# A change to a kernel

A Trainium2 kernel in Tile. Each change is traced through the code before it is run; then its result is given, and at the end why.

## The inputs

From the reference program:

~~~python
D_MODEL = 1024
BATCH = 1
SEQ = 256
DEPTH = 1
D_MIX = D_MODEL
ATTN_WIDTH = D_MIX // 2
CONV_WIDTH = D_MIX - ATTN_WIDTH
N_HEADS = 8
HEAD_DIM = ATTN_WIDTH // N_HEADS
CONV_KERNEL = 31
MOBA_BLOCK = 256
MOBA_TOPK = 3
Q_CHUNK = 64
ROPE_THETA = 10000.0
D_FF = -(-8 * D_MODEL // (3 * 256)) * 256
EPS = 1e-6
D_IN = 3 * ATTN_WIDTH + 2 * CONV_WIDTH
kernel_name = "hymba_conformer_moba_swiglu"
_drawn_inputs = setup_inputs
def setup_inputs(seed: int = 0) -> dict:
    key = jax.random.key(seed)
    ks = jax.random.split(key, 16)
    f32 = jnp.float32
    L = DEPTH
    def nrm(k, shape, scale):
        return jax.random.normal(k, shape, f32) * scale
    return {
        "x": jax.random.normal(ks[0], (BATCH, SEQ, D_MODEL), f32),
        "norm1_g": 1.0 + nrm(ks[1], (L, D_MODEL), 0.02),
        "w_in": nrm(ks[2], (L, D_MODEL, D_IN), D_MODEL ** -0.5),
        "glu_b": nrm(ks[3], (L, 2 * CONV_WIDTH), 0.02),
        "q_norm_g": 1.0 + nrm(ks[4], (L, HEAD_DIM), 0.02),
        "k_norm_g": 1.0 + nrm(ks[5], (L, HEAD_DIM), 0.02),
        "dw_w": nrm(ks[6], (L, CONV_KERNEL, CONV_WIDTH), CONV_KERNEL ** -0.5),
        "dw_b": nrm(ks[7], (L, CONV_WIDTH), 0.02),
        "conv_ln_g": 1.0 + nrm(ks[8], (L, CONV_WIDTH), 0.02),
        "conv_ln_b": nrm(ks[9], (L, CONV_WIDTH), 0.02),
        "w_out": nrm(ks[10], (L, D_MIX, D_MODEL), D_MIX ** -0.5),
        "norm2_g": 1.0 + nrm(ks[11], (L, D_MODEL), 0.02),
        "w_gate": nrm(ks[12], (L, D_MODEL, D_FF), D_MODEL ** -0.5),
        "w_up": nrm(ks[13], (L, D_MODEL, D_FF), D_MODEL ** -0.5),
        "w_down": nrm(ks[14], (L, D_FF, D_MODEL), D_FF ** -0.5),
    }
def setup_inputs(seed=0):
    import zlib
    import numpy as np
    out = dict(_drawn_inputs(seed))
    spreads = {}
    factors = {'norm1_g': 4.977,
     'glu_b': 6.43,
     'q_norm_g': 8.0,
     'k_norm_g': 8.0,
     'dw_b': 9.299,
     'conv_ln_g': 19.186,
     'conv_ln_b': 19.161,
     'norm2_g': 4.096}
    for name, (base, spread) in spreads.items():
        noise = np.random.default_rng([zlib.crc32(name.encode()), seed]).standard_normal(out[name].shape)
        drawn = base * np.exp(spread * noise) if base else spread * noise
        out[name] = __import__('jax').numpy.asarray(drawn.astype(out[name].dtype))
    for name, factor in factors.items():
        out[name] = (out[name] * factor).astype(out[name].dtype)
    return out
~~~

## The kernel

This version passes the check below.

~~~python
from contextlib import ExitStack
import numpy as np
import concourse.bass as bass
import concourse.tile as tile
from concourse import mybir
F32 = mybir.dt.float32
F32R = mybir.dt.float32r
I32 = mybir.dt.int32
BF16 = mybir.dt.bfloat16
AF = mybir.ActivationFunctionType
ALU = mybir.AluOpType
AX = mybir.AxisListType
P = 128
D = 1024
T = 256
NT = T // P
KT = D // P
W = 512
H = 8
HD = 64
FF = 2816
NF = FF // P
TAPS = 31
EPS = 1e-6
L = 288
NB = 47
BW = 2048
PIECE = 1024
R3 = 69
WARM = 18
RAW = 4
WGT = 7
LEAD = 4
HEAD_EXP = 1
HF_WAIT = 3
LN_WAIT = 2
NORM_WAIT = 3
CG_STEP = 6
SQ_STEP = 10
SPECTRA = 21
PW_GAP = 3
K_GAP = 2
Q_GAP = 2
QT_WAIT = 2
KT_WAIT = 3
S_WAIT = 4
GLU0_WAIT = 3
L1 = 8
L2 = 28
L3 = 34
W_FIRST = 1
SWAP = 31
SS_WAIT = 4
RES_WAIT = 0
TURN_WAIT = 2
EVICT = 1
LAST = 4
SUMS_WAIT = 6
WIDTHS = (W, W, W, T, W, W)
STARTS = (0, 512, 1024, 1536, 1792, 2304)
STAGES = ((0,), (1, 2), (3,), (4, 5))
def _halves(c):
    if c:
        return [(z, kh, half) for z in range(2) for kh in range(2) for half in range(2)]
    return [(z, kh, half) for kh in range(2) for z in range(2) for half in range(2)]
def _plan():
    base = 14
    block = {}
    for c, width in enumerate(WIDTHS):
        for z in range(2 if width == W else 1):
            for kh in range(2):
                block[c, z, kh] = base
                base += 1
    loads = [(i, "raw") for i in range(2, 14)]
    plain = lambda i: [(i, a, None, "load") for a in range(2)]
    sources = [p for i in range(14) for p in plain(i)]
    for stage in STAGES:
        second = [(block[stage[-1], z, kh], half) for z, kh, half in _halves(stage[-1])
                  if (stage[-1], z, kh) in block]
        second_pieces = [(i, half, None, "low" if len(stage) == 2 and j % 4 == 1 else "load")
                         for j, (i, half) in enumerate(second)]
        second_loads = [(i, "raw") for i, half in second if half == 0]
        if len(stage) == 1:
            loads += second_loads
            sources += second_pieces
            continue
        b11, b21, b12, b22 = (block[stage[0], z, kh] for z in range(2) for kh in range(2))
        loads += [(b11, "big_h"), (b12, "big_l"), (b21, "raw"), second_loads[0], (b22, "side")] + second_loads[1:]
        both = [(0, 1) for _ in range(7)]
        todo = [(b11, None, None), (b21, None, "load"), (b11, b12, (b12, b22)), (b22, None, None),
                (b11, b22, (b11, b21)), (b12, None, None), (b11, None, None)]
        for j in range(8):
            if j < 7:
                i, add, then = todo[j]
                sources += [(i, a, add, then) for a in range(2)]
            sources.append(second_pieces[j])
    for i in range(base, NB):
        loads.append((i, "raw"))
        sources += plain(i)
    return loads, sources
def _round12(a):
    i = np.ascontiguousarray(a, np.float32).view(np.uint32).astype(np.uint64)
    i = (i + 0x7FF + ((i >> 12) & 1)) & ~np.uint64(0xFFF)
    return i.astype(np.uint32).view(np.float32)
def _parts(a):
    hi = _round12(a)
    return np.stack([hi, a - hi], 1)
def _constants():
    t = np.arange(T)[:, None]
    f = np.arange(L // 2 + 1)[None, :]
    ang = 2 * np.pi * ((t * f) % L) / L
    c, s = np.cos(ang), np.sin(ang)
    alpha = np.where((f == 0) | (f == L // 2), 1.0, 2.0) / L
    fwd = np.concatenate([c[:, :P], -s[:, :P], c[:, P:], -s[:, P:], c[:, P:], -s[:, P:]], 1)
    fwd = _parts(fwd.astype(np.float32).reshape(NT, P, 324).transpose(1, 0, 2))
    ir, ii = (alpha * c).T, (-alpha * s).T
    inv = np.zeros((3, P, T))
    inv[0], inv[1] = ir[:P], ii[:P]
    inv[2, :R3] = np.concatenate([ir[P:], -ir[P:], ii[P:], ii[P:], np.ones((1, T))], 0)
    inv = _parts(inv.astype(np.float32).transpose(1, 0, 2))
    lag = (TAPS - 1 - np.arange(TAPS))[:, None]
    ang = 2 * np.pi * ((lag * f) % L) / L
    c, s = np.cos(ang), np.sin(ang)
    fw = np.concatenate([c[:, :P], -s[:, :P], c[:, P:], -s[:, P:], -s[:, P:], c[:, P:]], 1)
    fw = fw.astype(np.float32)
    hi = _round12(fw)
    taps = np.zeros((96, 324), np.float32)
    taps[0:TAPS], taps[32:32 + TAPS], taps[64:64 + TAPS] = hi, hi, fw - hi
    out = {"fwd": fwd, "inv": inv, "taps": taps}
    freq = np.power(np.float32(10000.0), -np.arange(0, HD, 2, dtype=np.float32) / np.float32(HD)).astype(np.float32)
    ang = np.arange(T, dtype=np.float32)[:, None] * freq[None, :]
    cos, sin = np.cos(ang.astype(np.float64)), np.sin(ang.astype(np.float64))
    tab = np.concatenate([cos, cos, -sin, sin], 1).astype(np.float32)
    out["rope"] = np.ascontiguousarray(tab.reshape(NT, P, 2 * HD).transpose(1, 0, 2))
    q, k = np.arange(P)[:, None], np.arange(P)[None, :]
    tri = np.where(k <= q, 0.0, -1e30)
    out["mask"] = np.concatenate([tri, np.zeros((P, P)), tri], 1).astype(np.float32)
    out["ident"] = np.eye(P, dtype=np.float32)
    return out
def keep_order(nc, tc):
    info = lambda: mybir.DependencyInfo(mybir.DependencyClass.NoSync, mybir.DependencyReason.DATA)
    last = {}
    for ins in list(nc.cur_bb.bb.instructions):
        if not hasattr(ins, "engine") or type(ins).__name__.startswith("BassTile"):
            continue
        if ins.engine in last:
            tc.add_manual_dep(ins, last[ins.engine].name, info(), reason="order")
        last[ins.engine] = ins
def build(nc, tc, t):
    with ExitStack() as ctx:
        _build(nc, tc, t, ctx)
    keep_order(nc, tc)
def _build(nc, tc, t, ctx):
    pool = lambda name, bufs=1, **kw: ctx.enter_context(tc.tile_pool(name=name, bufs=bufs, **kw))
    const = pool("const")
    keep = pool("keep")
    raw = pool("raw", RAW)
    wgt = pool("wgt", WGT)
    psum = pool("psum", 1, space=bass.MemoryType.PSUM)
    early_ctx = ExitStack()
    early = early_ctx.enter_context(tc.tile_pool(name="early", bufs=1))
    def mm_bank(name, cols=512):
        return psum.tile([P, cols], F32, name=name, tag="mm", bufs=4)
    def t_bank(name, tag="t"):
        return psum.tile([P, 512], F32, name=name, tag=tag, bufs=2)
    def work(name, tag, bufs, shape=(P, W), dt=F32):
        return early.tile(list(shape), dt, name=name, tag=tag, bufs=bufs)
    def load(pl, name, shape, eng=nc.sync, **kw):
        tl = pl.tile(shape, F32, name="c_" + name, **kw)
        eng.dma_start(tl, t[name])
        return tl
    heads3 = lambda ap: ap.rearrange("p (h d) -> p h d", h=H)
    tasks = []
    now = [0]
    def spawn(gen, wait=0):
        tasks.append([now[0] + wait, gen])
    def step():
        for task in list(tasks):
            while task in tasks and task[0] <= now[0]:
                try:
                    task[0] = now[0] + next(task[1])
                except StopIteration:
                    tasks.remove(task)
        now[0] += 1
    blocks, pieces = {}, []
    loads, sources = _plan()
    def load_next():
        while loads:
            i, home = loads.pop(0)
            if home == "raw":
                r = raw.tile([P, BW], F32, name=f"raw{i}", tag="raw")
            else:
                r = (late_pool[0] if home == "side" else keep).tile([P, BW], F32, name=f"raw{i}", tag=home)
            nc.sync.dma_start(r, t["w"][i - 2])
            blocks[i] = r
            if home == "raw":
                return
    def split(dst, src, eng):
        nc.scalar.activation(dst[0], src, AF.Copy)
        eng.tensor_tensor(dst[1], src, dst[0].bitcast(F32), op=ALU.subtract)
    def new_piece():
        j = len(pieces)
        pieces.append([wgt.tile([P, PIECE], F32R, name=f"w{s}{j}", tag="w" + s) for s in "hl"])
        return pieces[-1], j
    waiting = []
    late_pool = [None]
    cut = lambda a: slice(a * PIECE, (a + 1) * PIECE)
    def feed(upto):
        while len(pieces) <= min(upto + 1, len(sources) - 1):
            dst, j = new_piece()
            i, a, add, then = sources[j]
            src = blocks[i][:, cut(a)]
            if add is not None:
                nc.vector.tensor_tensor(src, src, blocks[add][:, cut(a)], op=ALU.add)
            nc.scalar.activation(dst[0], src, AF.Copy)
            waiting.append((dst, src, j))
        while waiting and waiting[0][2] <= upto:
            dst, src, j = waiting.pop(0)
            i, a, add, then = sources[j]
            if then == "low":
                nc.scalar.activation(dst[1], dst[0].bitcast(F32), AF.Copy, scale=-1.0)
                nc.gpsimd.dma_start(dst[1].bitcast(F32), src, accum_op=ALU.add)
            else:
                nc.vector.tensor_tensor(dst[1], src, dst[0].bitcast(F32), op=ALU.subtract)
            if type(then) is tuple:
                to, more = then
                nc.gpsimd.dma_start(blocks[to][:, cut(a)], t["w"][more - 2][:, cut(a)], accum_op=ALU.add)
            if then in ("load", "low") and a:
                load_next()
    def wpart(j, a):
        return [p[:, a * W:(a + 1) * W] for p in pieces[j]]
    def wtile(col, width):
        j, c = divmod(col, PIECE)
        return [p[:, c:c + width] for p in pieces[j]]
    def mm3(out, lhs, rhs, start, stop):
        nc.tensor.matmul(out, lhs[0], rhs[0], start=start, stop=False)
        nc.tensor.matmul(out, lhs[0], rhs[1], start=False, stop=False)
        nc.tensor.matmul(out, lhs[1], rhs[0], start=False, stop=stop)
    def seed(y, v):
        nc.vector.tensor_scalar(y.bitcast(I32), v.bitcast(I32), -0.5, 0x5F3759DF, op0=ALU.mult, op1=ALU.add)
    def newton(y, v, a):
        for _ in range(3):
            nc.gpsimd.tensor_tensor(a, y, y, op=ALU.mult)
            nc.gpsimd.tensor_tensor(a, a, v, op=ALU.mult)
            nc.gpsimd.tensor_scalar(a, a, -0.5, 1.5, op0=ALU.mult, op1=ALU.add)
            nc.gpsimd.tensor_tensor(y, y, a, op=ALU.mult)
    def rsqrt(pl, v, n, name):
        y = pl.tile([P, n], F32, name=name)
        a = pl.tile([P, n], F32, name=name + "a")
        seed(y, v)
        for _ in range(3):
            nc.vector.scalar_tensor_tensor(a, y, -0.5, y, op0=ALU.mult, op1=ALU.mult)
            nc.vector.tensor_tensor(a, a, v, op=ALU.mult)
            nc.vector.scalar_tensor_tensor(y, a, 1.5, y, op0=ALU.add, op1=ALU.mult)
        return y
    zeros = const.tile([P, T], BF16, name="zeros")
    nc.vector.memset(zeros, 0.0)
    one = const.tile([P, 1], F32, name="one")
    nc.vector.memset(one, 1.0)
    table = const.tile([P, 1], F32, name="table")
    g1 = load(const, "g1", [P, KT], nc.scalar)
    nc.scalar.activation(table, one, AF.Sigmoid)
    xT, w0 = [], []
    for j in range(KT // 2):
        r = raw.tile([P, BW], F32, name=f"first{j}", tag="raw")
        for kt in range(2):
            row = r[:, kt * (W + T):(kt + 1) * (W + T)]
            nc.sync.dma_start(row, t["first"][2 * j + kt])
            w0.append(row[:, 0:W])
            xT.append(row[:, W:])
    warm = t_bank("warm")
    for _ in range(WARM):
        nc.tensor.matmul(warm[:, 0:T], zeros[:, 0:P], zeros, start=True, stop=True)
    xh = keep.tile([P, KT, T], F32R, name="xh", tag="big_h")
    xl = keep.tile([P, KT, T], F32R, name="xl", tag="big_l")
    def split_x(kt):
        nc.scalar.activation(xh[:, kt, :], xT[kt], AF.Copy, scale=g1[:, kt:kt + 1])
        yield
        nc.vector.scalar_tensor_tensor(xl[:, kt, :], xT[kt], g1[:, kt:kt + 1], xh[:, kt, :].bitcast(F32),
                                       op0=ALU.mult, op1=ALU.subtract)
        yield
    def split_w(dst, src):
        nc.scalar.activation(dst[0], src, AF.Copy)
        yield
        nc.vector.tensor_tensor(dst[1], src, dst[0].bitcast(F32), op=ALU.subtract)
        yield
    xtok = []
    def load_xtok(i):
        xtok.append(early.tile([P, D], F32, name=f"xtok{i}", tag=("hh", "hl")[i]))
        nc.sync.dma_start(xtok[i], t["xtok"][i])
    for kt in range(KT):
        if kt % 2 == 0:
            dst, _ = new_piece()
        sl = slice(kt % 2 * W, kt % 2 * W + W)
        both = [split_x(kt), split_w([p[:, sl] for p in dst], w0[kt])]
        if kt < W_FIRST:
            both.reverse()
        for _ in range(2):
            for s in both:
                next(s)
        if kt == 1:
            load_next()
            rope = load(early, "rope", [P, NT, 2 * HD])
            gqk = load(early, "gqk", [P, 2, 2 * HD])
        elif kt == 3:
            load_next()
            load_xtok(0)
        elif kt == 5:
            load_xtok(1)
            load_next()
    ident = load(const, "ident", [P, P])
    load_next()
    taps = load(early, "taps", [96, 324], tag="Y", bufs=3)
    dwr = early.tile([96, W], F32, name="dwr", tag="Y", bufs=3)
    nc.sync.dma_start(dwr, t["dw_w"])
    mask = load(early, "mask", [P, 3 * P])
    G = {}
    spans = ((0, P), (P, P), (2 * P, R3 - 1))
    spl = (slice(0, P), slice(P, 3 * P))
    v = early.tile([P, NT + 2 * NT * H], F32, name="v")
    c = early.tile([P, NT + 2 * NT * H], F32, name="c")
    ca = early.tile([P, NT + 2 * NT * H], F32, name="ca")
    v1e = early.tile([P, NT], F32, name="v1e")
    nk = NT * H
    early_part, late_part = slice(0, nk + NT), slice(nk + NT, None)
    by_head = lambda a: {1: a[:, 0:nk].rearrange("p (i h) -> p i h", i=NT),
                         0: a[:, late_part].rearrange("p (i h) -> p i h", i=NT)}
    mq, cqk, rstd1 = by_head(v), by_head(c), c[:, nk:nk + NT]
    sums = early.tile([P, NT, 2], F32, name="sums1")
    cg = early.tile([P, 2, NT, 2 * HD], F32, name="cg")
    def tables_task():
        nc.vector.tensor_tensor(cg, rope[:, None].to_broadcast([P, 2, NT, 2 * HD]),
                                gqk[:, :, None, :].to_broadcast([P, 2, NT, 2 * HD]), op=ALU.mult)
        yield SQ_STEP - CG_STEP
        for i in range(NT):
            for a in range(2):
                sq = work(f"sqx{i}{a}", "sqx", 1)
                nc.scalar.activation(sq, xtok[i][:, a * W:(a + 1) * W], AF.Square, accum_out=sums[:, i, a:a + 1])
        x = v[:, nk:nk + NT]
        nc.gpsimd.tensor_tensor(x, sums[:, :, 0], sums[:, :, 1], op=ALU.add)
        nc.gpsimd.tensor_scalar(x, x, 1.0 / D, EPS, op0=ALU.mult, op1=ALU.add)
        nc.gpsimd.tensor_scalar(v1e, x, EPS, None, op0=ALU.mult)
        yield 2
        G["glub"] = load(early, "glub", [P, 2, W])
        G["cols"] = load(const, "cols", [P, 16])
    def spectra_task():
        tapr = early.tile([96, 324], F32R, name="tapr")
        nc.scalar.activation(tapr, taps, AF.Copy)
        dws = early.tile([96, W], F32R, name="dws")
        nc.scalar.activation(dws, dwr, AF.Copy)
        nc.vector.tensor_tensor(dws[32:64, :], dwr[32:64, :], dws[32:64, :].bitcast(F32), op=ALU.subtract)
        yield PW_GAP
        Ws = G["Ws"] = early.tile([P, 3, W], F32, name="Ws")
        for j, (o, n) in enumerate(spans):
            b = t_bank(f"pw{j}")
            nc.tensor.matmul(b[:n, :], tapr[:, o:o + n], dws, start=True, stop=True)
            nc.scalar.activation(Ws[:n, j, :], b[:n, :], AF.Copy)
            yield 1
    def rope_half(bank, z, i, name):
        hw = HD // 2
        p3 = heads3(bank)
        t1, t2 = (work(f"{name}t{a}{i}", "tmp", 6) for a in "12")
        t23 = heads3(t2)
        tab = lambda a, b: cg[:, z, i, None, a:b].to_broadcast([P, H, b - a])
        nc.vector.tensor_tensor(heads3(t1), p3, tab(0, HD), op=ALU.mult)
        nc.vector.tensor_tensor(t23[:, :, :hw], p3[:, :, hw:], tab(HD, HD + hw), op=ALU.mult)
        nc.vector.tensor_tensor(t23[:, :, hw:], p3[:, :, :hw], tab(HD + hw, 2 * HD), op=ALU.mult)
        sq = work(f"{name}sq{i}", "sq", 2)
        nc.scalar.activation(sq, bank, AF.Square)
        nc.vector.tensor_tensor(t1, t1, t2, op=ALU.add)
        return t1, lambda: nc.vector.tensor_reduce(mq[z][:, i, :], heads3(sq), axis=AX.X, op=ALU.add)
    def root(part):
        seed(c[:, part], v[:, part])
        newton(c[:, part], v[:, part], ca[:, part])
    def mean_square(z):
        for i in range(NT):
            nc.vector.tensor_scalar(mq[z][:, i, :], mq[z][:, i, :], 1.0 / HD, v1e[:, i:i + 1], op0=ALU.mult, op1=ALU.add)
    def k_task(banks):
        kr, totals = [], []
        for i in range(NT):
            t1, total = rope_half(banks[i], 1, i, "k")
            kr.append(t1)
            totals.append(total)
            yield K_GAP
        G["kr"] = kr
        for total in totals:
            total()
        mean_square(1)
        root(early_part)
    def transposed(rs, dst, name):
        for i in range(NT):
            b = t_bank(f"{name}T{i}").rearrange("p (a q) -> p a q", a=4)
            for a in range(4):
                nc.tensor.transpose(b[:, a, :], rs[i][:, a * P:(a + 1) * P], ident)
            nc.scalar.activation(dst[:, :, i * P:(i + 1) * P], b, AF.Copy)
            yield 1
    def first_norm():
        nc.vector.tensor_reduce(v[:, 0:NT], sums, axis=AX.X, op=ALU.add)
        nc.vector.tensor_scalar(v[:, 0:NT], v[:, 0:NT], 1.0 / D, EPS, op0=ALU.mult, op1=ALU.add)
        G["v1e"] = early.tile([P, NT], F32, name="v1e")
        nc.vector.tensor_scalar(G["v1e"], v[:, 0:NT], EPS, None, op0=ALU.mult)
    def q_task(banks):
        kqT = keep.tile([P, 2, 4, T], F32, name="kqT", tag="x2T")
        G["kT"], G["qT"] = kqT[:, 0], kqT[:, 1]
        qr, totals = [], []
        for i in range(NT):
            t1, total = rope_half(banks[i], 0, i, "q")
            totals.append(total)
            qr.append(t1)
            if i == 0:
                yield Q_GAP
        spawn(transposed(qr, G["qT"], "q"), QT_WAIT)
        yield 1
        for i in range(NT):
            r3 = heads3(G["kr"][i])
            nc.vector.tensor_tensor(r3, r3, cqk[1][:, i, :, None].to_broadcast([P, H, HD]), op=ALU.mult)
        spawn(transposed(G["kr"], G["kT"], "k"), KT_WAIT)
        yield 1
        for total in totals:
            total()
        mean_square(0)
        root(late_part)
        G["scq"] = early.tile([P, NT, H], F32, name="scq")
        nc.gpsimd.tensor_scalar(G["scq"], cqk[0], HD ** -0.5, None, op0=ALU.mult)
        for name, shape in (("fwd", [P, 2, NT, 324]), ("inv", [P, 2, 3, T])):
            tl = early.tile(shape, F32R, name=name)
            nc.gpsimd.dma_start(tl, t[name])
            G[name] = (tl[:, 0], tl[:, 1])
        yield S_WAIT
        G["sums"] = early.tile([P, NT, H], F32, name="sums")
        G["pT"] = [None] * H
        for j in range(H // 2):
            spawn(pair_task(j), 3 * j)
    def pair_task(j):
        banks = [t_bank(f"S{2 * j + a}", "s") for a in range(2)]
        for out, q, k in ((slice(0, P), slice(0, P), slice(0, P)), (slice(P, 3 * P), slice(P, T), slice(0, T))):
            for a in range(2):
                rows = slice(a * HD, (a + 1) * HD)
                nc.tensor.matmul(banks[a][:, out], G["qT"][rows, j, q], G["kT"][rows, j, k], start=True, stop=True)
        for a in range(2):
            spawn(head_task(2 * j + a, banks[a], a), 1)
        yield 0
    def head_task(h, S, odd):
        sm = work(f"sm{h}", "sm", 3, shape=(P, 3 * P))
        mx = work(f"mx{h}", "mx", 4, shape=(P, NT))
        for i in range(NT):
            nc.vector.tensor_tensor_reduce(out=sm[:, spl[i]], in0=S[:, spl[i]], in1=mask[:, spl[i]], op0=ALU.add,
                                           op1=ALU.max, scale=1.0, scalar=-3e38, accum_out=mx[:, i:i + 1])
        bi = work(f"bi{h}", "bi", 4, shape=(P, NT))
        scq = G["scq"]
        nc.vector.scalar_tensor_tensor(bi, mx, -1.0, scq[:, :, h], op0=ALU.mult, op1=ALU.mult)
        yield HEAD_EXP + odd
        p = work(f"p{h}", "p", 3, shape=(P, 3 * P))
        s = G["sums"][:, :, h]
        for i in range(NT):
            nc.scalar.activation(p[:, spl[i]], sm[:, spl[i]], AF.Exp, bias=bi[:, i:i + 1], scale=scq[:, i, h:h + 1],
                                 accum_out=s[:, i:i + 1])
        if h == H - 1:
            nc.scalar.activation(table, one, AF.Silu)
        yield 1
        rec = work(f"rec{h}", "rec", 2, shape=(P, NT))
        nc.vector.reciprocal(rec, s)
        for i in range(NT):
            nc.vector.tensor_scalar(p[:, spl[i]], p[:, spl[i]], rec[:, i:i + 1], 1.0, op0=ALU.mult, op1=ALU.mult)
        yield 2
        b = t_bank(f"pT{h}")
        for a in range(3):
            nc.tensor.transpose(b[:, a * P:(a + 1) * P], p[:, a * P:(a + 1) * P], ident)
        G["pT"][h] = work(f"pTs{h}", f"pTs{h}", 1, shape=(P, 3 * P))
        nc.scalar.activation(G["pT"][h], b[:, 0:3 * P], AF.Copy)
    def gate_task(banks):
        G["sg"] = early.tile([P, NT, W], F32, name="sgt", tag="sg")
        us = []
        for i in range(NT):
            u = work(f"ug{i}", "tmp", 6)
            nc.vector.scalar_tensor_tensor(u, banks[i], rstd1[:, i:i + 1], G["glub"][:, 1, :], op0=ALU.mult, op1=ALU.add)
            us.append(u)
        yield 2
        for i in range(NT):
            nc.scalar.activation(G["sg"][:, i, :], us[i], AF.Sigmoid)
        nc.scalar.activation(table, one, AF.Exp)
    def conv_task(banks):
        hh = early.tile([P, NT, W], F32R, name="hh", tag="hh")
        hl = early.tile([P, NT, W], F32R, name="hl", tag="hl")
        us = []
        for i in range(NT):
            u = work(f"ua{i}", "tmp", 6)
            nc.vector.scalar_tensor_tensor(u, banks[i], rstd1[:, i:i + 1], G["glub"][:, 0, :], op0=ALU.mult, op1=ALU.add)
            nc.vector.tensor_tensor(u, u, G["sg"][:, i, :], op=ALU.mult)
            nc.scalar.activation(hh[:, i, :], u, AF.Copy)
            us.append(u)
            if i:
                nc.vector.tensor_tensor(hl[:, 0, :], us[0], hh[:, 0, :].bitcast(F32), op=ALU.subtract)
            yield 1
        nc.vector.tensor_tensor(hl[:, 1, :], us[1], hh[:, 1, :].bitcast(F32), op=ALU.subtract)
        yield HF_WAIT
        fwd = G["fwd"]
        hf = []
        def spectrum(j):
            o, n = spans[j]
            b = t_bank(f"hf{j}", "s" if j < 2 else "t")
            for i in range(NT):
                mm3(b[:n, :], [f[:, i, o:o + n] for f in fwd], (hh[:, i, :], hl[:, i, :]), i == 0, i == NT - 1)
            hf.append(b)
        for j in range(2):
            spectrum(j)
            yield 1
        Ws = G["Ws"]
        Y = [work(f"Y{j}", "Y", 3) for j in range(3)]
        nc.sync.dma_start(Y[2][R3 - 1:R3, :], t["dw_b"])
        for j in range(2):
            pa, pb = (work(f"y{a}{j}", "tmp", 6) for a in "ab")
            nc.vector.tensor_tensor(pa, hf[0], Ws[:, j, :], op=ALU.mult)
            nc.vector.tensor_tensor(pb, hf[1], Ws[:, 1 - j, :], op=ALU.mult)
            nc.vector.tensor_tensor(Y[j], pa, pb, op=(ALU.subtract, ALU.add)[j])
        def third():
            spectrum(2)
            nc.vector.tensor_tensor(Y[2][:R3 - 1, :], hf[2][:R3 - 1, :], Ws[:R3 - 1, 2, :], op=ALU.mult)
        G["third"] = third
        while "vs" not in G:
            yield 1
        yh = early.tile([P, 3, W], F32R, name="yh", tag="hh")
        yl = early.tile([P, 3, W], F32R, name="yl", tag="hl")
        G["ys"] = [(yh[:n, j, :], yl[:n, j, :]) for j, n in enumerate((P, P, R3))]
        for j in range(3):
            n = P if j < 2 else R3
            split(G["ys"][j], Y[j][:n, :], nc.vector)
    def ln_task():
        inv = G["inv"]
        cv = []
        st = early.tile([P, NT, 6], F32, name="st")
        mv = early.tile([P, NT, 2], F32, name="mv")
        vv = early.tile([P, NT], F32, name="vv")
        for i in range(NT):
            b = t_bank(f"cv{i}", "s")
            for a, j in enumerate(range(3)):
                n = P if j < 2 else R3
                mm3(b, [m[:n, j, i * P:(i + 1) * P] for m in inv], G["ys"][j], a == 0, a == 2)
            cv.append(b)
        yield 1
        for i in range(NT):
            nc.vector.bn_stats(st[:, i, :], cv[i])
            nc.vector.bn_aggr(mv[:, i, :], st[:, i, :])
        nc.vector.tensor_scalar(vv, mv[:, :, 1], EPS, None, op0=ALU.add)
        lr = rsqrt(early, vv, NT, "lr")
        nb = early.tile([P, NT], F32, name="nb")
        nc.vector.scalar_tensor_tensor(nb, mv[:, :, 0], -1.0, lr, op0=ALU.mult, op1=ALU.mult)
        yield 3
        yn = []
        for i in range(NT):
            y = work(f"yn{i}", "tmp", 6)
            nc.scalar.activation(y, cv[i], AF.Identity, bias=nb[:, i:i + 1], scale=lr[:, i:i + 1])
            yn.append(y)
        yield LN_WAIT
        cs = early.tile([P, 4, T], F32, name="cs", tag="sg")
        mixh, mixl = G["mix"]
        lng, lnb = G["cols"][:, 8:12], G["cols"][:, 12:16]
        for a2 in range(2):
            b = t_bank(f"cT{a2}").rearrange("p (a q) -> p a q", a=2)
            for a in range(2):
                for i in range(NT):
                    c = 2 * a2 + a
                    nc.tensor.transpose(b[:, a, i * P:(i + 1) * P], yn[i][:, c * P:(c + 1) * P], ident)
            for a in range(2):
                c = 2 * a2 + a
                nc.scalar.activation(cs[:, c, :], b[:, a, :], AF.Silu, scale=lng[:, c:c + 1], bias=lnb[:, c:c + 1])
            sl = slice(4 + 2 * a2, 6 + 2 * a2)
            split((mixh[:, sl, :], mixl[:, sl, :]), cs[:, 2 * a2:2 * a2 + 2, :], nc.vector)
    spawn(tables_task(), CG_STEP)
    spawn(spectra_task(), SPECTRA)
    after = (k_task, q_task, gate_task, conv_task, None)
    unit = 0
    for chunk in range(5):
        banks = [mm_bank(f"p{chunk}{i}") for i in range(NT)]
        for kt in range(KT):
            step()
            feed(unit // 2 + 1 if unit < L1 else (unit + 3) // 2 if unit < L2 else unit // 2 + (3 if unit < L3 else LEAD))
            w = wtile(unit * W, W)
            unit += 1
            sls = [slice(i * P, (i + 1) * P) for i in range(NT)]
            order = [(i, a) for i in range(NT) for a in range(3)]
            if W_FIRST < unit <= SWAP:
                order = [(0, 0), (0, 2), (1, 0), (1, 2), (0, 1), (1, 1)]
            for i, a in order:
                nc.tensor.matmul(banks[i], (xh, xh, xl)[a][:, kt, sls[i]], w[a % 2], start=kt == 0 and a == 0,
                                 stop=kt == KT - 1 and a == 2 - (order[-1][1] == 1))
        if after[chunk]:
            spawn(after[chunk](banks))
    vs = G["vs"] = early.tile([P, NT, W], F32, name="vs", tag="sg")
    nc.scalar.activation(vs[:, 0, :], banks[0], AF.Copy, scale=rstd1[:, 0:1])
    nc.scalar.activation(vs[:, 1, :], banks[1], AF.Copy, scale=rstd1[:, 1:2])
    G["third"]()
    mix = G["mix"] = [keep.tile([P, KT, T], F32R, name="mix" + s, tag="big_" + s) for s in "hl"]
    O = [None, None]
    for h in range(H):
        feed(unit // 2 + LEAD)
        if h % 2 == 0:
            step()
        base, pair = (h % 2) * HD, h // 2
        if h % 4 == 0:
            O[h // 4] = mm_bank(f"O{h // 4}").rearrange("p (a q) -> p a q", a=2)
        o = O[pair // 2][base:base + HD, pair % 2, :]
        hs = slice(h * HD, (h + 1) * HD)
        nc.tensor.matmul(o, vs[:, 0, hs], G["pT"][h][:, 0:T], start=True, stop=False)
        nc.tensor.matmul(o[:, P:], vs[:, 1, hs], G["pT"][h][:, T:], start=False, stop=True)
        if h % 4 == 3:
            sl = slice(pair - 1, pair + 1)
            split([m[:, sl, :] for m in mix], O[h // 4], nc.vector)
    spawn(ln_task())
    x2 = keep.tile([P, NT, D], F32, name="x2", tag="x2T")
    for i in range(NT):
        nc.sync.dma_start(x2[:, i, :], t["xtok"][i])
    ffn = {"r": None}
    tok = lambda i: slice(i * P, (i + 1) * P)
    ticks = [0]
    def product(bank, lhs, w, start, stop, on=False):
        for a, (l, r) in enumerate(((lhs[0], w[0]), (lhs[0], w[1]), (lhs[1], w[0]))):
            nc.tensor.matmul(bank, l, r, start=start and a == 0, stop=stop and a == 2, skip_group_check=on)
        ticks[0] += 1
        if ticks[0] % 2 == 0:
            step()
    po = {}
    sums2 = const.tile([P, NT, 2], F32, name="sums2")
    def residual_task(i, n):
        cols = slice(n * W, n * W + W)
        nc.vector.tensor_tensor(x2[:, i, cols], po[i, n], x2[:, i, cols], op=ALU.add)
        sq = ffn["late"].tile([P, W], F32, name=f"sq{i}{n}", tag="sum", bufs=4)
        nc.scalar.activation(sq, x2[:, i, cols], AF.Square, accum_out=sums2[:, i, n:n + 1])
        yield 0
    def turn_task(n):
        g2 = G["cols"][:, 0:8]
        turned = []
        for a2 in range(2):
            b = t_bank(f"x2T{n}{a2}").rearrange("p (a q) -> p a q", a=2)
            for a in range(2):
                k = 4 * n + 2 * a2 + a
                for i in range(NT):
                    nc.tensor.transpose(b[:, a, tok(i)], x2[:, i, k * P:(k + 1) * P], ident)
            for a in range(2):
                k = 4 * n + 2 * a2 + a
                nc.scalar.activation(ffn["h"][:, k, :], b[:, a, :], AF.Copy, scale=g2[:, k:k + 1])
                nc.vector.scalar_tensor_tensor(ffn["l"][:, k, :], b[:, a, :], g2[:, k:k + 1],
                                               ffn["h"][:, k, :].bitcast(F32), op0=ALU.mult, op1=ALU.subtract)
                turned.append((k, b[:, a, :]))
        for k, b in turned:
            nc.scalar.activation(ffn["full"][:, k, :], b, AF.Copy, scale=g2[:, k:k + 1])
        yield 0
    step()
    at = 20
    for k in range(4):
        feed(at + LEAD)
        for i in range(NT):
            for n in range(2):
                if k == 0:
                    po[i, n] = mm_bank(f"po{i}{n}")
                product(po[i, n], [m[:, k, tok(i)] for m in mix], wpart(at, n), k == 0, False)
        at += 1
    early_ctx.close()
    late = ffn["late"] = late_pool[0] = pool("late")
    xg = late.tile([P, 2, KT, T], F32R, name="g2")
    ffn["h"], ffn["l"] = xg[:, 0], xg[:, 1]
    ffn["full"] = late.tile([P, KT, T], F32, name="full", tag="side")
    for n in range(2):
        for i in range(NT):
            for k in range(4):
                if i == 0 and k % 2 == 0:
                    feed(at + k // 2 + LEAD)
                product(po[i, n], [m[:, 4 + k, tok(i)] for m in mix], wpart(at + k // 2, k % 2), False, k == 3)
            spawn(residual_task(i, n), RES_WAIT)
            if n and i == 0:
                spawn(turn_task(0))
        at += 2
    spawn(turn_task(1), TURN_WAIT)
    acts = late.tile([P, 2, NF, T], F32R, name="act")
    def norm2_task():
        v2 = late.tile([P, NT], F32, name="v2")
        nc.vector.tensor_tensor(v2, sums2[:, :, 0], sums2[:, :, 1], op=ALU.add)
        nc.vector.tensor_scalar(v2, v2, 1.0 / D, EPS, op0=ALU.mult, op1=ALU.add)
        ffn["r"] = rsqrt(late, v2, NT, "rstd2")
        yield 0
    def silu(name, src, i, width=W):
        s = late.tile([P, W], F32, name=name, tag="sf", bufs=3)
        nc.scalar.activation(s[:, :width], src, AF.Silu, scale=ffn["r"][:, i:i + 1])
        return s
    def turned(c, i, u, nf):
        b = t_bank(f"aT{c}{i}").rearrange("p (a q) -> p a q", a=4)
        for a in range(nf):
            nc.tensor.transpose(b[:, a, :], u[:, a * P:(a + 1) * P], ident)
        f0 = STARTS[c] // P
        hi, lo = (acts[:, z, f0:f0 + nf, tok(i)] for z in range(2))
        nc.scalar.activation(hi, b[:, 0:nf, :], AF.Copy)
        yield 1
        nc.vector.tensor_tensor(lo, b[:, 0:nf, :], hi.bitcast(F32), op=ALU.subtract)
    def times(c, i, src, s, width=W):
        u = late.tile([P, W], F32, name=f"ac{c}{i}", tag="ac", bufs=2)
        nc.vector.scalar_tensor_tensor(u[:, :width], src, ffn["r"][:, i:i + 1], s[:, :width],
                                       op0=ALU.mult, op1=ALU.mult)
        return u
    def gate2_task(c, banks, width):
        ffn["s", c] = [silu(f"sf{c}{i}", banks[i][:, :width], i, width) for i in range(NT)]
        yield 0
    def up2_task(c, banks, width):
        ups = []
        for i in range(NT):
            ups.append(times(c, i, banks[i][:, W - width:] if width < W else banks[i], ffn["s", c][i], width))
            yield 1
        for i in range(NT):
            yield from turned(c, i, ups[i], width // P)
    def part(name):
        return late.tile([P, W], F32, name=name, tag="sum", bufs=4)
    xs = [acts[:, z, NF - 8:, :].rearrange("p f (b q) -> p (f b) q", b=2).rearrange("p (s k) q -> p s k q", s=4)
          for z in range(2)]
    def xsums_task():
        a = ffn["full"]
        A11, A12, A21, A22 = (a[:, 4 * kh:4 * kh + 4, tok(i)] for i in range(NT) for kh in range(2))
        s = [part(f"xs{j}").rearrange("p (k q) -> p k q", k=4) for j in range(4)]
        for j, (p, q, op) in enumerate(((A21, A22, ALU.subtract), (s[0], A11, ALU.subtract),
                                        (A11, A21, ALU.subtract), (A12, s[1], ALU.add))):
            nc.vector.tensor_tensor(s[j], p, q, op=op)
        yield 1
        for j in range(4):
            nc.scalar.activation(xs[0][:, j], s[j], AF.Copy)
        yield 2
        for j in range(4):
            nc.vector.tensor_tensor(xs[1][:, j], s[j], xs[0][:, j].bitcast(F32), op=ALU.subtract)
            yield 1
    S = {}
    def copied(name, bank):
        S[name] = part(name)
        nc.scalar.activation(S[name], bank, AF.Copy)
        yield 0
    def gate_first(c, bank):
        g = part(f"c11{c}")
        nc.vector.tensor_tensor(g, bank, S["s1"], op=ALU.add)
        yield 1
        S["g0"] = silu(f"sg0{c}", g, 0)
    def up_first(c, U, V):
        S["s2"] = part(f"s2{c}")
        nc.scalar.activation(S["s2"], U, AF.Copy)
        yield 1
        u = part(f"c12{c}")
        nc.vector.tensor_tensor(u, V, S["s2"], op=ALU.subtract)
        u = times(c, 0, u, S["g0"])
        yield 2
        yield from turned(c, 0, u, 4)
    def up_second(c, bank):
        S["u1"] = part(f"c22{c}")
        nc.vector.tensor_tensor(S["u1"], S["s5"], bank, op=ALU.subtract)
        yield 0
    def gate_second(c, bank):
        g = silu(f"sg1{c}", bank, 1)
        yield 1
        u = times(c, 1, S["u1"], g)
        yield 2
        yield from turned(c, 1, u, 4)
    g = (ffn["h"], ffn["l"])
    block = lambda kh, i: [[z[:, 4 * kh + k, tok(i)] for z in g] for k in range(4)]
    xsum = lambda j: [[z[:, j, k, :] for z in xs] for k in range(4)]
    def plain_units(c):
        banks = {}
        def unit(z, kh, half):
            if kh == half == 0:
                banks[z] = [mm_bank(f"fg{c}{z}{i}") for i in range(NT)]
            for k in (2 * half, 2 * half + 1):
                if k % 2 == 0:
                    feed(at[0] + LEAD)
                for i in range(NT):
                    product(banks[z][i], [a[:, 4 * kh + k, tok(i)] for a in g], wpart(at[0], k % 2),
                            kh == k == 0, kh == 1 and k == 3)
            at[0] += 1
            if kh == half == 1:
                spawn((gate2_task, up2_task)[z](c, banks[z], W), EVICT)
        return [lambda z=z, kh=kh, half=half: unit(z, kh, half) for z, kh, half in _halves(c)]
    def shared_units(c):
        U, V = (t_bank(f"{n}{c}", "s") for n in "UV")
        banks = {"U": U, "V": V}
        def unit(lhs, name, start, stop, after):
            if name == "W":
                banks["W"] = mm_bank(f"W{c}")
            for k in range(4):
                if k % 2 == 0:
                    feed(at[0] + LEAD)
                product(banks[name], lhs[k], wpart(at[0], k % 2), start and k == 0, stop and k == 3, not start)
                at[0] += k % 2
            if after:
                spawn(after(), EVICT)
        todo = ((block(0, 0), "U", True, True, lambda: copied("s1", U)),
                (block(1, 0), "W", True, True, lambda: gate_first(c, banks["W"])),
                (xsum(0), "V", True, True, lambda: copied("s5", V)),
                (xsum(3), "V", False, True, None),
                (xsum(1), "U", False, True, lambda: up_first(c, U, V)),
                (xsum(2), "U", False, True, lambda: up_second(c, U)),
                (block(1, 1), "U", False, True, lambda: gate_second(c, U)))
        return [lambda u=u: unit(*u) for u in todo]
    spawn(norm2_task(), SS_WAIT)
    spawn(xsums_task(), SUMS_WAIT)
    at = [at]
    for stage in STAGES:
        if len(stage) == 2:
            first, second = shared_units(stage[0]), plain_units(stage[1])
            for j in range(8):
                if j < 7:
                    first[j]()
                second[j]()
        elif WIDTHS[stage[0]] == W:
            for u in plain_units(stage[0]):
                u()
        else:
            c = stage[0]
            banks = [mm_bank(f"fg{c}{i}") for i in range(NT)]
            for k in range(KT):
                if k % 2 == 0:
                    feed(at[0] + k // 2 + LEAD)
                for i in range(NT):
                    product(banks[i], [a[:, k, tok(i)] for a in g], wpart(at[0] + k // 2, k % 2), k == 0, k == KT - 1)
            at[0] += 4
            spawn(gate2_task(c, banks, T), EVICT)
            spawn(up2_task(c, banks, T), EVICT + 1)
    at = at[0]
    pd = {(i, n): t_bank(f"pd{i}{n}", "s") if i == 0 else mm_bank(f"pd{i}{n}") for i in range(NT) for n in range(2)}
    order = [(f, i, n) for f in range(NF - LAST) for i in range(NT) for n in range(2)]
    order += [(f, i, n) for i in range(NT) for n in range(2) for f in range(NF - LAST, NF)]
    for f, i, n in order:
        if i == n == 0:
            feed(at + f + LEAD)
        product(pd[i, n], [acts[:, z, f, tok(i)] for z in range(2)], wpart(at + f, n), f == 0, f == NF - 1)
        if f == NF - 1:
            o = late.tile([P, W], F32, name=f"o{i}{n}", tag="sum", bufs=4)
            nc.vector.tensor_tensor(o, pd[i, n], x2[:, i, n * W:n * W + W], op=ALU.add)
            nc.sync.dma_start(t["out"][i][:, n * W:n * W + W], o)
def _layout(a):
    A = {k: np.asarray(v) for k, v in a.items()}
    x = A["x"][0]
    w_in = A["w_in"][0]
    chunks = [w_in[:, 512:1024], w_in[:, 0:512], w_in[:, 2048:2560], w_in[:, 1536:2048], w_in[:, 1024:1536]]
    parts = []
    for c in chunks:
        c = c.reshape(2, 4, P, W).transpose(0, 2, 1, 3)
        parts.append(c.reshape(2, P, BW))
    wo = A["w_out"][0].reshape(2, 4, P, 2, W)
    parts.append(wo[0].reshape(2, 2, P, D).transpose(0, 2, 1, 3).reshape(2, P, BW))
    parts.append(wo[1].transpose(2, 1, 0, 3).reshape(2, P, BW))
    gate, up = (A[n][0].reshape(2, 4, P, FF) for n in ("w_gate", "w_up"))
    cut = lambda w, kh, a, b: w[kh, :, :, a:b].transpose(1, 0, 2)
    for a, width in zip(STARTS, WIDTHS):
        if width == W:
            for w in (gate, up):
                for kh in range(2):
                    parts.append(cut(w, kh, a, a + W).reshape(1, P, BW))
        else:
            for kh in range(2):
                both = np.concatenate([cut(w, kh, a, a + width) for w in (gate, up)], 2)
                parts.append(both.reshape(1, P, BW))
    parts.append(A["w_down"][0].reshape(NF // 2, 2, P, D).transpose(0, 2, 1, 3).reshape(NF // 2, P, BW))
    colize = lambda v: v.reshape(-1, P).T
    rep = lambda v: np.broadcast_to(v, (P,) + v.shape)
    gqk = []
    for n in ("q_norm_g", "k_norm_g"):
        g = A[n][0]
        gqk.append(np.concatenate([g, g[32:], g[:32]]))
    return {
        "w": np.concatenate(parts, 0)[2:],
        "first": np.concatenate([w_in[:, 512:1024].reshape(KT, P, W), x.T.reshape(KT, P, T)], 2),
        "xtok": x.reshape(NT, P, D),
        "g1": colize(A["norm1_g"][0]),
        "cols": np.concatenate([colize(A["norm2_g"][0]), colize(A["conv_ln_g"][0]), colize(A["conv_ln_b"][0])], 1),
        "glub": rep(A["glu_b"][0].reshape(2, W)),
        "gqk": rep(np.stack(gqk)),
        "dw_w": np.tile(np.concatenate([A["dw_w"][0], np.zeros((1, W), np.float32)], 0), (3, 1)),
        "dw_b": A["dw_b"],
    }
def kernel(**inputs):
    import concourse.bacc as _bacc
    from concourse.bass_utils import run_bass_kernel_spmd as _run
    arrays = {**_layout(inputs), **_constants()}
    nc = _bacc.Bacc("TRN2", target_bir_lowering=False, num_devices=1)
    arrays = {k: np.ascontiguousarray(v) for k, v in arrays.items()}
    t = {k: nc.dram_tensor(k, v.shape, mybir.dt.from_np(v.dtype), kind="ExternalInput").ap() for k, v in arrays.items()}
    t["out"] = nc.dram_tensor("out", (NT, P, D), F32, kind="ExternalOutput").ap()
    with tile.TileContext(nc) as tc:
        build(nc, tc, t)
    r = _run(nc, [arrays], core_ids=[0])
    o = np.asarray(r.results[0]["out"])
    return np.ascontiguousarray(o).reshape(1, T, D)
~~~

## The check

Each version is built for the chip and then run in the instruction-level simulator with its race detector on. The run must end, and the outputs must be finite and agree with the reference within bounds. A version can fail by a data race, a semaphore race, a deadlock, NaN or inf, wrong values, a read of memory that it has not written, or a refusal by the build. The simulator fills memory that was never written with NaN and refuses most reads of bytes that still belong to an earlier tile. Tile gives a tile its slot at its first write; tiles of one tag take their slots in the order in which the code first writes them, while other ready work may be reordered; a deadlock over slots is found when the kernel is built.

## Change 1, to the kernel above

~~~diff
--- before.py
+++ after.py
@@ -77,7 +77,7 @@
     for stage in STAGES:
         second = [(block[stage[-1], z, kh], half) for z, kh, half in _halves(stage[-1])
                   if (stage[-1], z, kh) in block]
-        second_pieces = [(i, half, None, "low" if len(stage) == 2 and j % 4 == 1 else "load")
+        second_pieces = [(i, half, None, "load")
                          for j, (i, half) in enumerate(second)]
         second_loads = [(i, "raw") for i, half in second if half == 0]
         if len(stage) == 1:
@@ -85,10 +85,11 @@
             sources += second_pieces
             continue
         b11, b21, b12, b22 = (block[stage[0], z, kh] for z in range(2) for kh in range(2))
-        loads += [(b11, "big_h"), (b12, "big_l"), (b21, "raw"), second_loads[0], (b22, "side")] + second_loads[1:]
+        loads += [(b11, "big_h"), (b12, "big_l"), second_loads[0], (b22, "side"), second_loads[1],
+                  (b21, "raw")] + second_loads[2:]
         both = [(0, 1) for _ in range(7)]
-        todo = [(b11, None, None), (b21, None, "load"), (b11, b12, (b12, b22)), (b22, None, None),
-                (b11, b22, (b11, b21)), (b12, None, None), (b11, None, None)]
+        todo = [(b11, None, None), (b11, b12, (b12, b22)), (b11, b22, (b11, b21)), (b21, None, "load"),
+                (b12, None, None), (b22, None, None), (b11, None, None)]
         for j in range(8):
             if j < 7:
                 i, add, then = todo[j]
@@ -624,7 +625,7 @@
     def residual_task(i, n):
         cols = slice(n * W, n * W + W)
         nc.vector.tensor_tensor(x2[:, i, cols], po[i, n], x2[:, i, cols], op=ALU.add)
-        sq = ffn["late"].tile([P, W], F32, name=f"sq{i}{n}", tag="sum", bufs=4)
+        sq = ffn["late"].tile([P, W], F32, name=f"sq{i}{n}", tag="sum", bufs=5)
         nc.scalar.activation(sq, x2[:, i, cols], AF.Square, accum_out=sums2[:, i, n:n + 1])
         yield 0
     def turn_task(n):
@@ -707,7 +708,7 @@
         for i in range(NT):
             yield from turned(c, i, ups[i], width // P)
     def part(name):
-        return late.tile([P, W], F32, name=name, tag="sum", bufs=4)
+        return late.tile([P, W], F32, name=name, tag="sum", bufs=5)
     xs = [acts[:, z, NF - 8:, :].rearrange("p f (b q) -> p (f b) q", b=2).rearrange("p (s k) q -> p s k q", s=4)
           for z in range(2)]
     def xsums_task():
@@ -734,10 +735,7 @@
         nc.vector.tensor_tensor(g, bank, S["s1"], op=ALU.add)
         yield 1
         S["g0"] = silu(f"sg0{c}", g, 0)
-    def up_first(c, U, V):
-        S["s2"] = part(f"s2{c}")
-        nc.scalar.activation(S["s2"], U, AF.Copy)
-        yield 1
+    def up_first(c, V):
         u = part(f"c12{c}")
         nc.vector.tensor_tensor(u, V, S["s2"], op=ALU.subtract)
         u = times(c, 0, u, S["g0"])
@@ -785,11 +783,11 @@
             if after:
                 spawn(after(), EVICT)
         todo = ((block(0, 0), "U", True, True, lambda: copied("s1", U)),
+                (xsum(0), "V", True, True, lambda: copied("s5", V)),
+                (xsum(1), "U", False, True, lambda: copied("s2", U)),
                 (block(1, 0), "W", True, True, lambda: gate_first(c, banks["W"])),
-                (xsum(0), "V", True, True, lambda: copied("s5", V)),
-                (xsum(3), "V", False, True, None),
-                (xsum(1), "U", False, True, lambda: up_first(c, U, V)),
                 (xsum(2), "U", False, True, lambda: up_second(c, U)),
+                (xsum(3), "V", False, True, lambda: up_first(c, V)),
                 (block(1, 1), "U", False, True, lambda: gate_second(c, U)))
         return [lambda u=u: unit(*u) for u in todo]
     spawn(norm2_task(), SS_WAIT)
@@ -825,7 +823,7 @@
             feed(at + f + LEAD)
         product(pd[i, n], [acts[:, z, f, tok(i)] for z in range(2)], wpart(at + f, n), f == 0, f == NF - 1)
         if f == NF - 1:
-            o = late.tile([P, W], F32, name=f"o{i}{n}", tag="sum", bufs=4)
+            o = late.tile([P, W], F32, name=f"o{i}{n}", tag="sum", bufs=5)
             nc.vector.tensor_tensor(o, pd[i, n], x2[:, i, n * W:n * W + W], op=ALU.add)
             nc.sync.dma_start(t["out"][i][:, n * W:n * W + W], o)
 def _layout(a):
~~~

### Trace

1. Hunks.
- `second_pieces`: every piece is "load"; the "low" path (ScalarE negate plus GpSimd accumulate-DMA) is no longer used.
- `loads`: `second_loads[0]`, b22 ("side") and `second_loads[1]` move ahead of b21; touches tags raw (4 slots), big_h, big_l, side.
- `todo` in `_plan`: new order of weight pieces, of in-place adds on `blocks`, and of accumulate-DMAs.
- `sq`, `part`, `o`: tag "sum" in pool late, 4 to 5 slots.
- `up_first`: the copy of U into s2 is removed from it.
- `todo` in `shared_units`: new order on banks U, V (tag "s") and W (tag "mm"); `copied("s2", U)` is added.

2. Weight values. B11, B21 are gate halves and B12, B22 are up halves. In `feed`, `add` is an in-place VectorE add before the split. A tuple `then` is an accumulate-DMA from DRAM `t["w"][more - 2]` after the low split.
- todo0: B11.
- todo1: b11 += b12 gives B11+B12; afterwards b12 += B22.
- todo2: b11 += b22 gives B11+B12+B22; afterwards b11 += B21.
- todo3: B21. todo4: B12+B22. todo5: B22. todo6: the sum of all four.

Does todo1's add read b12 before the DMA alters it? The add is written in the first loop of `feed` and the DMA in the second loop for the same piece and columns `cut(a)`. Tile orders the DMA after that read. Likewise todo2's DMA follows the low split that reads b11. todo6 reads b11 after it.

3. Products. xs0=A21−A22, xs1=xs0−A11, xs2=A11−A21, xs3=A12+xs1. The units pair with the pieces in order:
- U=A11·B11 (s1).
- V=xs0(B11+B12) (s5).
- U+=xs1(B11+B12+B22) (s2).
- W=A12·B21, since `block(1, 0)` is kh 1, tokens 0.
- U+=xs2(B12+B22).
- V+=xs3·B22.
- U+=A22·(sum), from `block(1, 1)`.

The pairs are those of the old version. U receives the same four terms in the same order, and V the same two. `gate_first` gives A11B11+A12B21. `up_first` forms V−s2 after V's second term, with s2 copied three units earlier. `up_second` forms s5−U after the third U term.

4. Is each bank read written before the next accumulation on that bank? `spawn(after(), EVICT)` makes the task due at now+1. `product` steps every second call, so the task runs at the second step, after four products. The following plain unit has 2×2=4 products, so the read is written at its end, before the next shared unit. For j=6, `second[6]` is again four products. U read by `copied("s2", U)` is next written at unit 4; U read by `up_second` at unit 6. V read by `copied("s5", V)` continues at unit 5. Continuing units have `start` False. Each bank is its own tile, so no other group clears its bits. The Trainium skill, "PSUM — Partial Sum Buffer", states that a synchronised read in the middle of a group is allowed.

5. Python names. `S["s2"]` is set after unit 2, and `S["g0"]` one yield after `gate_first` (unit 3); both are read after unit 5. `S["u1"]` is set after unit 4 and read after unit 6. In stage (4,5) each is overwritten before its use.

6. Does `blocks[i]` exist when `feed` needs it? `load_next` runs through one raw entry. It is called four times at the start (blocks 2–5), then once per piece with `a` set and "load". Blocks 0 and 1 come by `new_piece` directly and trigger nothing. So finishing raw block n loads raw block n+4, with the non-raw entries before it.
- Raw order: …14, 15, 16, 17, then 22, 23, 19(b21), 24, 25, then 26, 27.
- The list is 18 big_h, 20 big_l, 22, 21 side, 23, 19, 24, 25.
- `_halves(0)` consumes 14, 16, 15, 17. The call after 14 loads 18, 20, 22; after 16, 21 and 23; after 15, 19; after 17, 24.
- Stage (1,2) consumes second pieces 22a, 22b, 23a, 23b, 24a, 24b, 25a, 25b at j=0…7, with b21 at j=3. The calls come after 22b (j=1, loads 25), after 19 (loads 26), after 23b (27), after 24b (28, 30 and 32), and after 25b (31 and 33).
- After 26, block 29 loads; after 27, block 34.

All entries precede their use. The call count equals the old one, where "low" with a=1 also loaded.

7. Raw slots. A load follows the code of the last reader of a finished raw block, so at most four are live. When 25 loads, the live blocks are 23, 19, 24, 25. No slot is awaited from a later reader.

8. Single-slot homes.
- Block 21 takes "side" from `full`, whose readers are in `xsums_task`. Gate/up pieces begin at index 28: 14 is 28–29, 16 is 30–31. The load comes when piece 31 is split, `feed(at + LEAD)` with at=27, during the n=1 half of the out-projection. `late_pool[0]` is set by then.
- The code therefore writes `raw21` at `feed(27+4)`: for n=1, at=26, i=0, k=2 gives 26+1+4=31.

Has `full` been written by then? `turn_task(0)` is spawned under `if n and i == 0`, after the k loop of n=1, i=0. That is after `feed(31)`. In the old list b22 came with `second_loads[1]`, the third call, after block 15 (piece 33, at=29), when both turn tasks were written. Now the DMA into `raw21` is the first write of tag "side", ahead of the first write to `ffn["full"]`.

9. Following it. `late` has `bufs=1`, and "side" gives no other count. Slots go by first write in code order, so `raw21` takes the only slot. `full` waits for the release of `raw21`, whose last reader is the todo5 split and whose first is todo2's add. The xs operands come from `full` through `xsums_task`. The ScalarE copy `ffn["full"][:, k, :]` stands in `keep_order`'s chain before the ScalarE splits of pieces 32 onward, the copies of block 21 among them. The copy waits for the slot, and the slot waits for later ScalarE instructions: a cycle.

10. Index check. Pieces 0–19 are w_in (10 blocks), `at = 20`, four k trips give 24, n=0 ends at 26. `feed(31)` pops pieces up to 31. Piece 30 was popped at k=0 (`feed(30)`); piece 31 has a=1 and "load". The calls after blocks 10–13 load 14–17, so the call after 14 (piece 29, `feed(29)`) stops at 22, and the call at piece 31 loads 21. The count holds.

11. Remaining places. The fifth "sum" slot adds 2 KiB per partition; the total is not formed here, so a space refusal stays possible. Blocks 18 and 20 load at the same call as before. "sum" liveness with five slots fits.

12. Weighing. The arithmetic, bank reads and raw slots close. The order of first writes on tag "side" is reversed on every schedule, which makes a slot cycle that the build should find. Lack of space for the extra 2 KiB is the only rival, and it is merely possible. The forecast is a deadlock.

Verdict before the run: it deadlocks (chance of passing: 6 in 100).

### Result

The version deadlocked.

~~~text
DeadlockException: Deadlock detected!
Tile x2T10_1222 (needed by I-1223, InstMatmult from kernel.py::639) is waiting for a slot of tag 't' of pool 'psum' (bufs=2); all of that tag's slots are held by x2T00_1160, x2T01_1169.
Tile full_1082 (needed by I-1178, InstActivation from kernel.py::647) is waiting for a slot of tag 'side' of pool 'late' (bufs=1); all of that tag's slots are held by raw21_1141.
Tile raw19_1214 (needed by I-1215, InstDMACopy from kernel.py::195) is waiting for a slot of tag 'raw' of pool 'raw' (bufs=4); all of that tag's slots are held by raw15_1006, raw17_1063, raw22_1101, raw23_1143.
If the tiles on a line above must be live at the same time, raise bufs= for their tag or give some of them another tag.
  line 878, in kernel: with tile.TileContext(nc) as tc:
~~~

## Trying a fix

Steps 8 and 9 found it. `raw21_1141` holds the one slot of tag `side`, `full_1082` needs it for I-1178, and `x2T10_1222` and `raw19_1214` wait behind. The entry `(b22, "side")` must move one call later, where the old list had it; the raw order stays.

~~~diff
--- before.py
+++ after.py
@@ -86,5 +86,5 @@
             continue
         b11, b21, b12, b22 = (block[stage[0], z, kh] for z in range(2) for kh in range(2))
-        loads += [(b11, "big_h"), (b12, "big_l"), second_loads[0], (b22, "side"), second_loads[1],
+        loads += [(b11, "big_h"), (b12, "big_l"), second_loads[0], second_loads[1], (b22, "side"),
                   (b21, "raw")] + second_loads[2:]
         both = [(0, 1) for _ in range(7)]
~~~

Block 21 now loads after piece 33, once `turn_task(0)` has written `full`; piece 42 is its first reader. The DMA and `raw19` behind it wait for `xsums_task`, whose code before it needs neither. In stage (4, 5), block 31 loads after piece 59, before its use at piece 68. Pools const, keep, raw, wgt and late sum to about 201 KiB, under 208. A fault hidden in the reordered units or banks is the remaining risk, and looks small. Chance of passing: 90 in 100.

The patched version passed the check.

The pass, not repeated on a chip, confirms that moving `(b22, "side")` one call later cures the fault. It also settles the space doubt: the build fits with `bufs=5`. The patch adds no wait by hand and gives up no part of the change; only blocks 21 and 31, the `b22` of each shared stage, load later than the change had them. The same line serves stage (4, 5), so no other place needs mending. No run tested the hunks one by one.

## Why change 1 failed

The rule, stated with the check, is that tiles of one tag get their slot in the code order of their first writes, and "side" has one slot.

What protected these lines before the change was the place of the call. `raw21` loaded at piece 33, inside `feed(29+4)`, after `turn_task(0)` had written `full`. `full` then held the slot, and the DMA waited for `xsums_task`, which needs nothing from block 21.

On a chip. The build stops while the instructions are being ordered, so no program exists and nothing reaches a chip.

The trace in hindsight. The forecast was right. Steps 8 and 9 decided it.

False steps:
- Step 6, "Raw order: …14, 15, 16, 17": `second_loads` follows `_halves(0)`, so the order is 14, 16, 15, 17.
- Step 8, "when both turn tasks were written": only `turn_task(0)` was. `turn_task(1)` runs at the third step, after `feed(33)`; the ids `raw19_1214` and `x2T10_1222` agree.
- Step 8, "`feed(at + LEAD)` with at=27": the call there is `feed(at + k // 2 + LEAD)` with `at` 26, as the step's next lines have it; the sum of 31 is right.
- Step 9, "pieces 32 onward": `feed(31)` already writes the ScalarE copy of piece 32, so the copies behind the `full` write start at 33.

The space doubt of step 11, left open without a total, is settled: the patched version keeps `bufs=5` and builds. Its pass also agrees with steps 2 to 5, in the simulator.

To carry over. When a load list is reordered and an entry goes into a one-slot tag shared with another tile, compute the `feed` call that issues its DMA. Check that the earlier tenant's first write comes before that call in the code, and that its last use needs nothing that waits for the loaded tile.
